# A change to a kernel

A Trainium2 kernel in Tile. Each change is traced through the code before it is run; then its result is given, and at the end why.

## The inputs

From the reference program:

~~~python
D_MODEL = 1024
BATCH = 1
SEQ = 2048
DEPTH = 2
DEC_BATCH = 8
DEC_SEQ = 4
PAST_LEN = 4096
PAGE_SIZE = 128
N_MIXERS = 2
N_ATTN_LAYERS = (DEPTH + N_MIXERS - 1) // N_MIXERS
N_RWKV_LAYERS = DEPTH // N_MIXERS
N_META = 16
RMS_EPS = 1e-6
A_HEADS = 16
A_KV_HEADS = 4
A_GROUP = A_HEADS // A_KV_HEADS
A_HEAD_DIM = 64
A_WIDTH = A_HEADS * A_HEAD_DIM
A_KV_WIDTH = A_KV_HEADS * A_HEAD_DIM
WINDOW = 128
BLOCK = 128
N_BUCKETS = 32
MAX_DISTANCE = 128
R_HEAD_DIM = 64
R_HEADS = D_MODEL // R_HEAD_DIM
R_WIDTH = R_HEADS * R_HEAD_DIM
DECAY_LORA = 64
ICLR_LORA = 64
GN_EPS = 64e-5
N_SHIFT_MIX = 6
kernel_name = "hybrid_swa_sink_rwkv7_step"
_drawn_inputs = setup_inputs
def setup_inputs(seed: int = 0) -> dict:
    key = jax.random.key(seed)
    ks = jax.random.split(key, 32)
    nrm = jax.random.normal
    f32 = jnp.float32
    NA, NR = N_ATTN_LAYERS, N_RWKV_LAYERS
    return {
        "x_prompt": nrm(ks[0], (BATCH, SEQ, D_MODEL), f32),
        "x_sample": nrm(ks[1], (DEC_BATCH, DEC_SEQ, D_MODEL), f32),
        "cache_win_k": nrm(ks[2], (NA, DEC_BATCH, min(WINDOW, PAST_LEN), A_KV_HEADS, A_HEAD_DIM), f32),
        "cache_win_v": nrm(ks[3], (NA, DEC_BATCH, min(WINDOW, PAST_LEN), A_KV_HEADS, A_HEAD_DIM), f32),
        "state_wkv": 0.3 * nrm(ks[4], (NR, DEC_BATCH, R_HEADS, R_HEAD_DIM, R_HEAD_DIM), f32),
        "state_shift": nrm(ks[5], (NR, DEC_BATCH, D_MODEL), f32),
        "meta_tokens": nrm(ks[6], (N_META, D_MODEL), f32),
        "rel_bias_table": 0.5 * nrm(ks[7], (N_BUCKETS, A_HEADS), f32),
        "norm_gain": 1.0 + 0.05 * nrm(ks[8], (DEPTH, D_MODEL), f32),
        "final_gain": 1.0 + 0.05 * nrm(ks[9], (D_MODEL,), f32),
        "attn_w_in": nrm(ks[10], (NA, D_MODEL, 2 * A_WIDTH + 2 * A_KV_WIDTH), f32) * D_MODEL ** -0.5,
        "attn_sinks": 0.5 * nrm(ks[11], (NA, A_HEADS), f32),
        "attn_w_out": nrm(ks[12], (NA, A_WIDTH, D_MODEL), f32) * A_WIDTH ** -0.5,
        "rwkv_mu": jax.random.uniform(ks[13], (NR, N_SHIFT_MIX, D_MODEL), f32),
        "rwkv_w_in": nrm(ks[14], (NR, 4, D_MODEL, R_WIDTH), f32) * D_MODEL ** -0.5,
        "rwkv_w0": -1.0 + 0.5 * nrm(ks[15], (NR, R_WIDTH), f32),
        "rwkv_w1": nrm(ks[16], (NR, D_MODEL, DECAY_LORA), f32) * D_MODEL ** -0.5,
        "rwkv_w2": 0.5 * nrm(ks[17], (NR, DECAY_LORA, R_WIDTH), f32) * DECAY_LORA ** -0.5,
        "rwkv_a0": 0.5 * nrm(ks[18], (NR, R_WIDTH), f32),
        "rwkv_a1": nrm(ks[19], (NR, D_MODEL, ICLR_LORA), f32) * D_MODEL ** -0.5,
        "rwkv_a2": 0.5 * nrm(ks[20], (NR, ICLR_LORA, R_WIDTH), f32) * ICLR_LORA ** -0.5,
        "rwkv_k_k": 0.85 + 0.05 * nrm(ks[21], (NR, R_WIDTH), f32),
        "rwkv_k_a": 1.0 + 0.05 * nrm(ks[22], (NR, R_WIDTH), f32),
        "rwkv_r_k": 0.1 * nrm(ks[23], (NR, R_HEADS, R_HEAD_DIM), f32),
        "rwkv_ln_gamma": 1.0 + 0.05 * nrm(ks[24], (NR, R_WIDTH), f32),
        "rwkv_ln_beta": 0.02 * nrm(ks[25], (NR, R_WIDTH), f32),
        "rwkv_w_out": nrm(ks[26], (NR, R_WIDTH, D_MODEL), f32) * R_WIDTH ** -0.5,
    }
def setup_inputs(seed=0):
    import zlib
    import numpy as np
    out = dict(_drawn_inputs(seed))
    spreads = {}
    factors = {'attn_sinks': 8.0, 'rwkv_k_k': 4.482, 'rwkv_ln_gamma': 2.707, 'rwkv_ln_beta': 6.633}
    for name, (base, spread) in spreads.items():
        noise = np.random.default_rng([zlib.crc32(name.encode()), seed]).standard_normal(out[name].shape)
        drawn = base * np.exp(spread * noise) if base else spread * noise
        out[name] = __import__('jax').numpy.asarray(drawn.astype(out[name].dtype))
    for name, factor in factors.items():
        out[name] = (out[name] * factor).astype(out[name].dtype)
    return out
~~~

## The kernel

This version passes the check below. Parts that the changes do not touch are left out, as marked.

~~~python
import math
from contextlib import ExitStack
import numpy as np
import concourse.bass as bass
import concourse.tile as tile
from concourse import mybir
from concourse._compat import with_exitstack
F32 = mybir.dt.float32
F16 = mybir.dt.float16
I32 = mybir.dt.int32
AF = mybir.ActivationFunctionType
ALU = mybir.AluOpType
# ... lines 13 to 15 left out
P = 128
D = 1024
KC = 8
NB = 8
# ... lines 20 to 24 left out
def tile_hybrid_step(ctx: ExitStack, tc: tile.TileContext, a, o, c):
    nc = tc.nc
    v_, s_, g_, t_ = nc.vector, nc.scalar, nc.gpsimd, nc.tensor
# ... lines 28 to 36 left out
        v_.scalar_tensor_tensor(out=out, in0=in0, scalar=scalar, in1=in1, op0=op0, op1=op1)
# ... lines 38 to 41 left out
    dramr = ctx.enter_context(tc.tile_pool(name="dramr", bufs=3, space=DRAM))
# ... lines 43 to 45 left out
    g_.memset(mhalf, -0.5)
# ... lines 47 to 57 left out
    def scratch(name, shape, dt=F32):
        return [dram.tile(shape(t), dt, name=f"{name}_{t}") for t in range(NT + 1)]
    y0_d = scratch("y0", lambda t: [P, 2, KC, ntok(t)], F16)
    h1_d = scratch("h1", lambda t: [ntok(t), D])
    v_d = scratch("v", lambda t: [ntok(t), 2, 512])
    def per_block(name, shape, dt=F32):
        return [dram.tile(shape(width[b]), dt, name=f"{name}_{b}") for b in range(len(blocks))]
# ... lines 65 to 74 left out
    def rms_scale(pool, x, n, junk):
# ... lines 76 to 78 left out
        g_.tensor_scalar(out=ms[:n], in0=ssq[:n], scalar1=1.0 / D, scalar2=1e-6, op0=ALU.mult, op1=ALU.add)
        rs = pool.tile([P, 1], F32, name="rs", bufs=2)
        tt(g_, rs[:n], ms[:n], mhalf[:n, 0:1], ALU.pow)
# ... lines 82 to 95 left out
    def dense_steps(ps, w, x):
        for kc in range(KC):
# ... lines 98 to 100 left out
            yield 0.64
    def load_block(wpool, stg, tag, pieces, shape, name, gain=None, wtag=None, late=False, **kw):
# ... lines 103 to 106 left out
        if gain is not None:
            stt(st, st, WSC, gain.broadcast_to([P] + shape), ALU.mult, ALU.mult)
            split(w[:, :, 0, :], w[:, :, 1, :], st)
        else:
# ... lines 111 to 113 left out
            else:
                act(st, st, scale=WSC)
                tt(g_, w[:, :, 1, :], st, w[:, :, 0, :], ALU.subtract)
# ... lines 117 to 121 left out
    w2h_d = dram.tile([P, 2, D], F16, name="w2h_d")
    w2l_d = dram.tile([66, 2, D], F16, name="w2l_d")
    def lora_factors(pool, tag):
        for q, (wn, bn) in enumerate((("rwkv_w2", "rwkv_w0"), ("rwkv_a2", "rwkv_a0"))):
            st = pool.tile([P, D], F32, name="w2st", tag=tag)
            dma(st[0:64], a[wn][0])
            dma(st[64:65], a[bn])
            sp = pool.tile([65, 2, D], F16, name="w2sp", tag=tag)
# ... lines 130 to 136 left out
        ch, kp = i // 4, i % 4
# ... lines 138 to 153 left out
    ws = wsx.enter_context(tc.tile_pool(name="ws", bufs=1, reuse_waits="tile"))
    with ExitStack() as ph:
        cs = ph.enter_context(tc.tile_pool(name="c0", bufs=1))
        wk = ph.enter_context(tc.tile_pool(name="wk0", bufs=1))
        pd = ph.enter_context(tc.tile_pool(name="pd0", bufs=2, space=PSUM))
        pa = ph.enter_context(tc.tile_pool(name="pa0", bufs=1, space=PSUM))
        big = ph.enter_context(tc.tile_pool(name="big0", bufs=4))
# ... lines 161 to 163 left out
        def load_x(t):
            n = ntok(t)
            x = big.tile([P, D], F32, name="x", tag="big")
            if t == 0:
                g_.memset(x[0:32], 0.0)
# ... lines 169 to 173 left out
        def prep(b):
            nb = width[b]
            xp = wk.tile([P, 2, KC, nb], F16, name="xp", tag="xp", bufs=1)
            for t in blocks[b]:
                n, off = ntok(t), place[t][1]
                x = load_x(t)
                xn = big.tile([P, D], F32, name="xn", tag="big")
# ... lines 181 to 222 left out
        v_.tensor_scalar(out=sinks, in0=sinks, scalar1=8.0, scalar2=None, op0=ALU.mult)
# ... lines 224 to 275 left out
        def softmax(s, rows, nh, w, sk):
            mx = wk.tile([P, 16], F32, name="mx", bufs=3)
            v_.tensor_reduce(out=mx[:rows, :nh], in_=s, axis=AX.X, op=ALU.max)
# ... lines 279 to 281 left out
            es = wk.tile([P, 16], F32, name="es", bufs=3)
            tt(v_, es[:rows, :nh], sk, mx[:rows, :nh], ALU.subtract)
            act(es[:rows, :nh], es[:rows, :nh], AF.Exp, scale=0.125)
# ... lines 285 to 287 left out
            tt(v_, sm[:rows, :nh], sm[:rows, :nh], es[:rows, :nh], ALU.add)
            v_.reciprocal(out=sm[:rows, :nh], in_=sm[:rows, :nh])
            tt(v_, s, s, sm[:rows, :nh].unsqueeze(2).broadcast_to([rows, nh, w]), ALU.mult)
        def store_y(t, y):
            n = ntok(t)
            yp = wk.tile([P, 2, KC, n], F16, name="yp", tag="yp", bufs=1)
            split(yp[:, 0], yp[:, 1], y)
            dma(y0_d[t], yp)
        def attend(t, kpair, koff, kprev, poff, vt, vprev, qp, gT, off):
            for gi in range(2):
                oT = pa.tile([P, 4, P], F32, name="oT", tag="oT", bufs=1)
                for half in range(2):
# ... lines 300 to 313 left out
                    tt(g_, ss, ss, bias[:, 4 * kv:4 * kv + 4, :], ALU.add)
# ... lines 315 to 349 left out
        def sample_attend(y0):
            sS = smp.tile([P, NB, 160], F32, name="sS")
            nmask = smp.tile([P, NB, 32], F32, name="nmask")
# ... lines 353 to 356 left out
            g_.memset(brow, 0.0)
            ssink = smp.tile([P, 1], F32, name="ssink")
            g_.memset(ssink, 0.0)
# ... lines 360 to 364 left out
            v_.tensor_copy(out=sS[:, :, 0:128], in_=cm[:, None, :].broadcast_to([P, NB, 128]))
            v_.tensor_copy(out=sS[:, :, 128:160], in_=nmask)
            for b in range(NB):
                nv = sS[:, b, 128 + 4 * b:132 + 4 * b]
                tt(v_, nv, nv, brow[:, 0:4], ALU.add)
            qS = smp.tile([P, NB, KC, 4], F32, name="qS")
# ... lines 371 to 381 left out
            for b in range(NB):
                dma(o["new_k_s"][0, b].rearrange("s h d -> s (h d)")[124:128, :], kts[4 * b:4 * b + 4])
                dma(o["new_v_s"][0, b].rearrange("s h d -> s (h d)")[124:128, :], vs0[4 * b:4 * b + 4])
            for b in range(NB):
# ... lines 386 to 400 left out
            softmax(sS, P, NB, 160, ssink[:, 0:1].broadcast_to([P, NB]))
            os_ = pa.tile([P, 8, 32], F32, name="oT", tag="oT", bufs=1)
            for b in range(NB):
# ... lines 404 to 418 left out
        smp = sx.enter_context(tc.tile_pool(name="smp", bufs=1))
# ... lines 420 to 422 left out
        for b in range(nblk):
# ... lines 424 to 426 left out
            else:
                w_o = [load_block(ws, big, "big", out_rows(kp, ch), [2, 512], f"wo{ch}{kp}", None, f"ws{ch * 4 + kp}", late=True) for ch in range(2) for kp in range(4)]
                w_r = [load_block(ws, big, "big", [(whole, rw[0][:, :, i * P:(i + 1) * P])], [KC, P], f"wr{i}", None,
                                  f"ws{8 + i}", late=True) for i in range(8)]
            if b == 0:
# ... lines 432 to 439 left out
                g_.memset(kprev, 0.0)
                v_.tensor_copy(out=kprev[:, :, :, 112:128], in_=kp[:, :, :, 16:32])
                vprev = smp.tile([P, 256], F32, name="vprev0")
                g_.memset(vprev, 0.0)
# ... lines 444 to 466 left out
        v_.tensor_copy(out=kt_o.rearrange("p (i c) -> p i c", i=2), in_=ktm[:, 0:2, :])
# ... lines 468 to 471 left out
    wp = wpx.enter_context(tc.tile_pool(name="w1", bufs=1, reuse_waits="tile"))
# ... lines 473 to 494 left out
    def load_consts():
# ... lines 496 to 499 left out
        w2h = wp.tile([P, 2, D], F16, name="w2h")
        dma(w2h, w2h_d)
        w2l = wp.tile([66, 2, D], F16, name="w2l")
        dma(w2l, w2l_d)
        k_k = vec("k_k", "rwkv_k_k")
        v_.tensor_scalar(out=k_k, in0=k_k, scalar1=-1.0, scalar2=None, op0=ALU.mult)
        k_a = vec("k_a", "rwkv_k_a")
        k_b = wp.tile([P, KC, 1], F32, name="k_b")
        v_.tensor_scalar(out=k_b, in0=k_a, scalar1=-0.5, scalar2=1.0, op0=ALU.mult, op1=ALU.add)
        k_h = wp.tile([P, KC, 1], F32, name="k_h")
        v_.tensor_scalar(out=k_h, in0=k_a, scalar1=0.5, scalar2=None, op0=ALU.mult)
# ... lines 511 to 523 left out
        for i in range(2):
            l2 = wp.tile([66, 2, 256], F16, name=f"l2_{i}")
            g_.memset(l2[64:66], 1.0)
# ... lines 527 to 529 left out
    with ExitStack() as ph:
        cs = ph.enter_context(tc.tile_pool(name="c1", bufs=1, reuse_waits="tile"))
        wk = ph.enter_context(tc.tile_pool(name="wk1", bufs=1, reuse_waits="tile"))
        big = ph.enter_context(tc.tile_pool(name="big1", bufs=4, reuse_waits="tile"))
        pd = ph.enter_context(tc.tile_pool(name="pd1", bufs=5, space=PSUM, reuse_waits="tile"))
        pm = ph.enter_context(tc.tile_pool(name="pm1", bufs=2, space=PSUM, reuse_waits="tile"))
        pl = ph.enter_context(tc.tile_pool(name="pl1", bufs=1, space=PSUM, reuse_waits="tile"))
        st_ = {"xlast": None}
        def stage1(b):
# ... lines 539 to 542 left out
            else:
                g_.memset(xn[:, :, 0:1], 0.0)
            for t in blocks[b]:
                n, off = ntok(t), place[t][1]
                yp = wk.tile([P, 2, KC, n], F16, name="yp", tag="yp", bufs=2)
                dma(yp, y0_d[t])
                h = big.tile([P, D], F32, name="h", tag="big")
                if t == 0:
                    g_.memset(h[0:32], 0.0)
# ... lines 552 to 555 left out
                for ch in range(2):
                    ps = pd.tile([P, 512], F32, name="pd", tag="pd")
                    dense_xs(ps[:n], lambda kc, part: w_o[ch * 4 + kc // 2][:, kc % 2, part, :],
                             lambda kc, part: yp[:, part, kc, :])
# ... lines 560 to 562 left out
                xs = big.tile([P, D], F32, name="xs", tag="big")
# ... lines 564 to 578 left out
        def shift_out(src, rows, dst):
            sh = big.tile([8, D], F32, name="sh", tag="big")
# ... lines 581 to 586 left out
        def delta(b, xn):
# ... lines 588 to 590 left out
            if b > 0:
                tt(g_, dx, xn[:, :, 0:nb], xc, ALU.subtract)
            else:
                st = big.tile([8, D], F32, name="sst", tag="big")
# ... lines 595 to 598 left out
                g_.memset(dx[:, :, 0:1], 0.0)
# ... lines 600 to 647 left out
        for b in range(nblk):
# ... lines 649 to 655 left out
            for _ in range(-(-8 // nblk)):
                if loads:
                    loads.pop(0)()
    with ExitStack() as ph:
        wk = ph.enter_context(tc.tile_pool(name="wk2", bufs=1, reuse_waits="tile"))
        wv = ph.enter_context(tc.tile_pool(name="wv", bufs=1, reuse_waits="tile"))
        pd = ph.enter_context(tc.tile_pool(name="pd2", bufs=6, space=PSUM, reuse_waits="tile"))
        pm = ph.enter_context(tc.tile_pool(name="pm2", bufs=2, space=PSUM, reuse_waits="tile"))
        c32 = lambda x: x.rearrange("p g (c j) -> p g c j", j=32)
        XM = 2
        def inputs(b):
# ... lines 667 to 674 left out
            if b > 0:
                tt(g_, dx, xn[:, :, 0:nb], xn[:, :, 1:nb + 1], ALU.subtract)
# ... lines 677 to 679 left out
        def runs(b):
            res = []
            for i, (t, off, n, kind) in enumerate(units):
                if t in blocks[b]:
                    res.append((i, place[t][1] + off, n, kind))
            return res
        def spans(b):
# ... lines 687 to 689 left out
            return [([i], off, n, kind) for i, off, n, kind in rs]
        def scaled(b, i0, ps, span, pes, sq, rkh):
            us, off, n, kind = span
            nch, c0 = n // 32, off // 32
# ... lines 694 to 698 left out
            W = 33 if kind != "s" else 32
            lw = wk.tile([P, 2, nch, W], F32, name="lw", tag="lw", bufs=1)
            aa = wk.tile([P, 2, n], F32, name="aa", tag="aa", bufs=1)
            if kind != "s":
                g_.memset(lw[:, :, :, 0], 0.0)
# ... lines 704 to 706 left out
            g_.tensor_scalar(out=Pt, in0=Pt, scalar1=DECAY, scalar2=DECAY, op0=ALU.mult, op1=ALU.add)
            lwf = lw.rearrange("p g c j -> p (g c j)")
            v_.tensor_tensor_scan(out=lwf, data0=rst0 if kind == "s" else rst[:, :2 * nch * 33], data1=lwf, initial=0.0,
# ... lines 710 to 713 left out
            if kind == "s":
# ... lines 715 to 719 left out
                v_.tensor_copy(out=pes[us[0]][:, gs], in_=lw[:, :, 0, 3:32:4])
            else:
                Pp = lw[:, :, :, 0:32]
                for x, i in enumerate(us):
# ... lines 724 to 726 left out
            tt(g_, kk, k, k_k[:, gs].broadcast_to([P, 2, n]), ALU.mult)
            act(sq[:, :, cols], kk, AF.Square)
            bk = ws.tile([P, 2, nch, 64], F32, name="bko", tag=f"ws{4 + (i0 // 2) % 2}")
            ar = ws.tile([P, nch, 2, 64], F32, name="aro", tag=f"ws{6 + (i0 // 2) % 2}")
# ... lines 731 to 735 left out
            tt(g_, k, aa, k, ALU.mult)
# ... lines 737 to 740 left out
            dma(bk_d[b][:, gs, c0:c0 + nch, :], bk)
            dma(ar_d[b][:, c0:c0 + nch, gs, :], ar)
            tt(g_, rkh[:, :, cols], r, k, ALU.mult)
# ... lines 744 to 747 left out
        def norms(b, hp):
# ... lines 749 to 756 left out
            for i, off, n, kind in runs(b):
# ... lines 758 to 766 left out
        for x, b in enumerate(order):
# ... lines 768 to 771 left out
            pes = {i: wk.tile([P, KC, 8 if kind == "s" else n // 32], F32, name="peo", tag=f"pe{x % 2}", bufs=2)
                   for x, (i, off, n, kind) in enumerate(runs(b))}
# ... lines 774 to 802 left out
            if follow is not None:
# ... lines 804 to 811 left out
                             lambda kc, part: prv[kc // 4][:, (kc // 2) % 2, part, kc % 2, off:off + n])
                    act(res[:n, :, 4 * ch:4 * ch + 4, :], ps[:n].rearrange("p (g e d) -> p e g d", e=2, d=64), scale=1.0 / WSC)
                dma(v_d[t].rearrange("n e x -> n (e x)"), res[:n].rearrange("p e g d -> p (e g d)"))
                for x in sums:
                    head_sums(hp, *x)
                sums = []
            norms(b, hp)
# ... lines 819 to 827 stand in the diff
        pf = ph.enter_context(tc.tile_pool(name="pf", bufs=2, space=PSUM, reuse_waits="tile"))
        pr = ph.enter_context(tc.tile_pool(name="pr", bufs=1, space=PSUM, reuse_waits="tile"))
        SQ = 1
        nbuf = {"L": 6, "BK": 4, "Z": 3}
        smk = cs.tile([P, 64], F32, name="smk")
        dma(smk, c["wmask"])
        smk_s = cs.tile([P, 64], F32, name="smk_s")
        dma(smk_s, c["wmask_s"])
        smk_a = cs.tile([P, 32], F32, name="smk_a")
        v_.tensor_copy(out=smk_a, in_=smk_s[:, 0:32])
        for i in range(2):
            g_.memset(smk[64 * i:64 * i + 32, 0:32], 0.0)
            g_.memset(smk_s[64 * i:64 * i + 32, 0:32], 0.0)
        bmk = cs.tile([P, NB], F32, name="bmk")
# ... lines 842 to 844 left out
        LSs = []
        for i in range(4):
            st = ls.tile([P, 2, KC, 64], F32, name=f"LS_{i}", tag=f"LS_{i}")
            for e, es_ in HS:
                g_.tensor_copy(out=st[es_, e], in_=ident[es_, None, es_].broadcast_to([64, KC, 64]))
            LSs.append(st)
        Zs = [ls.tile([P, 2, KC, 64], F32, name=f"Z_{i}", tag=f"Z_{i}") for i in range(nbuf["Z"])]
# ... lines 852 to 859 stand in the diff
            for i in range(8):
                w = ls.tile([P, 2, 2, 512], F16, name=f"{key}{i}", tag=f"{key}{i}")
                dma(w, wsp_d[m][i])
                dst.append(w)
        def late_consts():
            for dst, key in ((lng, "rwkv_ln_gamma"), (lnb, "rwkv_ln_beta")):
                gv = a[key].rearrange("o (g e d) -> o e g d", e=2, d=64)
                for e in range(2):
                    dma(dst[:, e], gv[:, e].broadcast_to([P, 8, 64]))
            dma(fg, a["final_gain"].rearrange("(o d) -> o d", o=1).broadcast_to([P, D]))
        class Unit:
            pass
        def begin(idx, t, off, n, kind):
            u = Unit()
            u.idx, u.t, u.off, u.n, u.kind = idx, t, off, n, kind
            u.nch = n // 32
            u.np = (u.nch + 1) // 2
            u.cols = slice(off, off + n)
            u.Z, u.LS = [], [None, None]
            u.blk, u.c0 = place[t][0], (place[t][1] + off) // 32
            return u
        def scores(u, c2):
            nch = u.nch
            mk = smk_s if u.kind == "s" else smk
            w = min(2, nch - 2 * c2)
            L = u.L[c2]
            c0 = u.c0 + 2 * c2
            for e, ps_ in HS:
                with tc.high_priority(offset=5000):
                    g_.memset(L[OS[e], e], 0.0)
                dma(L[ps_, e].rearrange("p c g x -> p (c g x)"), ar_d[u.blk][ps_, c0:c0 + w].rearrange("p c g x -> p (c g x)"))
            for half in range(2):
                hs = slice(half * 4, half * 4 + 4)
                BK = u.BK[half]
                ps = pz.tile([P, 4, 2, 64], F32, name="pz", tag="pz")
                for j in range(4):
                    for cc in range(w):
                        mm(ps[64 * cc:64 * cc + 64, j], BK[:, j, 2 * c2 + cc, :], L[:, :, cc, half * 4 + j, :], True, True)
                for cc in range(w):
                    r0 = 64 * cc
                    for e in range(2):
                        la = u.LAs[32 * (1 - e):32 * (1 - e) + 32, half, 2 * c2 + cc]
                        if u.kind == "s":
# ... lines 903 to 905 left out
                    for e in range(2):
                        tt(v_, L[OS[e], e, cc, hs, :], ps[r0:r0 + 64, :, e, :],
                           mk[r0:r0 + 64, None, :].broadcast_to([64, 4, 64]), ALU.mult)
        def inverse(u):
            nch = u.nch
            nl = nch * 16
            la_d = dramr.tile([2, nl // 2, 32, 32], F32, name="la_d", tag=f"la_d{nch}")
            tt_d = dramr.tile([32, 4, 4 * nch * 32], F32, name="tt_d", tag=f"tt_d{nch}")
# ... lines 914 to 923 stand in the diff
            X, XT = XX[:, 0], XX[:, 1]
            ln = wk.tile([P, 32], F32, name="ln", tag="ln", bufs=2)
            if nch < 4:
                g_.memset(LA, 0.0)
                g_.memset(ln, 1.0)
            for hh in range(2):
                dma(LA[hh * 64:hh * 64 + nl], la_d.rearrange("e l j i -> (e l) j i"))
                dma(ln[hh * 64:hh * 64 + nl], ln_d[u.idx].rearrange("q c g i -> (q c g) i"))
            tt(eng, LA, LA, ln.unsqueeze(2).broadcast_to([P, 32, 32]), ALU.mult)
            dma(X, c["laneid"])
            for j in range(16 if u.kind == "m" else 0, 31):
                cc, w = j // 2 + 1, 31 - j
                tt(eng, XT[:, :cc, :w], LA[:, j:j + 1, j + 1:].broadcast_to([P, cc, w]),
# ... lines 937 to 943 stand in the diff
            dma(TT[:, :nch].rearrange("p c g i -> p (c g i)"), tt_d.rearrange("k q x -> q k x"))
        def quad(e, gh):
            return 32 * (gh + 2 * (1 - e))
        def elementwise(u):
            u.pe = wk.tile([P, KC, 8 if u.kind == "s" else u.nch], F32, name="pe", tag="pe", bufs=4)
            dma(u.pe, pe_d[u.idx])
            if u.kind != "m":
                u.bont = wk.tile([P, 16], F32, name="bont", tag="bont", bufs=4)
                dma(u.bont[:u.n], bo_d[u.idx])
            u.BK = []
            for half in range(2):
                hs = slice(half * 4, half * 4 + 4)
                if u.kind == "p":
# ... lines 957 to 964 stand in the diff
            u.LAs = wk.tile([64, 2, u.nch, 4, 32], F32, name="LAs", tag="LAs", bufs=1)
# ... lines 966 to 976 stand in the diff
            inverse(u)
            yield 0.8
        Zcount = [0]
        def new_Z(u, ch):
            Z = Zs[Zcount[0] % nbuf["Z"]]
            Zcount[0] += 1
            for e in range(2):
                load_v(u, ch, e, Z)
            return Z
        def load_v(u, ch, e, Z):
            b0, r0 = OS[e].start, u.off + ch * 32
            dma(Z[b0 + 32:b0 + 64, e].rearrange("p g d -> p (g d)"), v_d[u.t][r0:r0 + 32, e, :])
        LScount = [0]
# ... lines 990 to 996 stand in the diff
            for half in range(2):
                hs = slice(half * 4, half * 4 + 4)
                ps = pk.tile([P, 4, 2, 64], F32, name="kt", tag="kt", bufs=1)
                for j in range(4):
                    t_.transpose(out=ps[:w * 64, j].rearrange("p e d -> p (e d)"),
                                 in_=u.BK[half][:, j, 2 * c2:2 * c2 + w, :].rearrange("p c x -> p (c x)"), identity=ident)
                for cc in range(w):
                    for e in range(2):
                        act(u.LS[c2][cc][OS[e], e, hs, :], ps[cc * 64:cc * 64 + 64, :, e, :])
        def solve(u, ch, Z, RU, R0s):
            for i in range(4):
                for gh in range(2):
                    for e in range(2):
                        q = slice(quad(e, gh), quad(e, gh) + 32)
                        m = mm(RU[q, 1, i, :], u.TT[q, ch, i, :], R0s[q, i, :], True, True)
            for gh in range(2):
                for e in range(2):
                    b0, q0 = OS[e].start, quad(e, gh)
                    last = act(Z[b0:b0 + 32, e, gh * 4:gh * 4 + 4, :], RU[q0:q0 + 32, 1])
            return m, last
        anchors = {}
        def released():
            st = ExitStack()
            for x in anchors.values():
                st.enter_context(tc.issue_after(x))
            return st
        def run(gen, budget=None):
            with released():
                while budget is None or budget > 0:
                    x = next(gen, None)
                    if x is None:
                        return
                    if budget is not None:
                        budget -= x
        def chain(u, ch):
            Z, L, LS = u.Z[ch], u.L[ch // 2][:, :, ch % 2], u.LS[ch // 2][ch % 2]
            RU = pr.tile([P, 2, 4, 64], F32, name="RU", tag="RU", bufs=1)
            for i in range(4):
                for gh in range(2):
                    for e in range(2):
                        gr, q0 = gh * 4 + i, quad(e, gh)
                        anchors["PE"] = mm(RU[q0:q0 + 32, 0, i, :], L[:, e, gr, 0:32], Z[:, e, gr, :], True, True)
            if ch + 1 < u.nch:
                Zn = new_Z(u, ch + 1)
                u.Z.append(Zn)
            elif u.next is not None:
                Zn = new_Z(u.next, 0)
                u.next.Z.append(Zn)
            else:
                Zn = None
            R0s = wk.tile([P, 4, 64], F32, name="R0s", tag="R0s", bufs=1)
            anchors["ACT"] = act(R0s, RU[:, 0])
            yield
            anchors["PE"], anchors["ACT"] = solve(u, ch, Z, RU, R0s)
            yield
            Sp = pr.tile([P, KC, 64], F32, name="Sp", tag="Sp", bufs=1)
            for gr in range(KC):
                for e, ps_ in HS:
                    anchors["PE"] = mm(Sp[ps_, gr, :], LS[:, e, gr, :], Z[:, e, gr, :], True, True)
            if Zn is None:
# ... lines 1057 to 1061 left out
        def outputs(u, ch):
            if ch == 0:
                u.Y = [pr.tile([P, KC, 64], F32, name=f"Y{e}", tag=f"Y{e}", bufs=1) for e in range(2)]
            for gr in range(KC):
                for e in range(2):
                    mm(u.Y[e][32 * ch:32 * ch + 32, gr, :], u.L[ch // 2][:, e, ch % 2, gr, 32:64],
                       u.Z[ch][:, e, gr, :], True, True)
        def sample_chain(u):
# ... lines 1070 to 1078 stand in the diff
                sl = sls[0]
# ... lines 1080 to 1086 stand in the diff
                act(ST.rearrange("p b v -> p (b v)"), ps.rearrange("p a b -> p (a b)"))
                return ST
            for gr in range(KC):
                ST = old_state(gr)
                Am = Ams[gr % 2]
                v_.memset(Am, 0.0)
                for e, ps_ in HS:
                    for b in range(NB):
                        av = Am[ps_, b].rearrange("p (x t) -> p x t", x=2)[:, :, 4 * b:4 * b + 4]
                        v_.tensor_copy(out=av, in_=L[ps_, e, gr].rearrange("p (x t) -> p x t", x=2)[:, :, 4 * b:4 * b + 4])
                ps = pz.tile([P, 512], F32, name="pz", tag="pz")
                for b in range(NB):
                    for e, ps_ in HS:
                        mm(ps[ps_, 0:64], Am[ps_, b, :], ST[ps_, b, :], b == 0, b == NB - 1)
                for e, ps_ in HS:
                    q0 = quad(e, gr // 4)
                    act(R0s[q0:q0 + 32, gr % 4, :], ps[e * 64:e * 64 + 32, 0:64])
                    act(ysum[:, e, gr, :], ps[e * 64 + 32:e * 64 + 64, 0:64])
                if gr % 2 == 1:
                    yield 0.8
            RU = pr.tile([P, 2, 4, 64], F32, name="RU", tag="RU", bufs=1)
            for gr in range(KC):
                for e in range(2):
                    q0 = quad(e, gr // 4)
                    mm(RU[q0:q0 + 32, 0, gr % 4, :], L[OS[e], e, gr, 0:32], Z[OS[e], e, gr, :], True, True)
            tt(v_, R0s, R0s, RU[:, 0], ALU.add)
            solve(u, 0, Z, RU, R0s)
            u.Y = []
            for e in range(2):
                ps = pz.tile([P, KC, 64], F32, name="pz", tag="pz")
                for gr in range(KC):
                    mm(ps[0:32, gr, :], L[OS[e], e, gr, 32:64], Z[OS[e], e, gr, :], True, True)
                tt(v_, ysum[:, e], ysum[:, e], ps[0:32], ALU.add)
                u.Y.append(ysum[:, e])
            u.Ys = ysum
            yield 0.8
            u.done = True
            for gr in range(KC):
                ST = old_state(gr)
                um = ums[gr % 2]
                for e in range(2):
                    tt(v_, um[OS[e]], Z[OS[e], e, gr, None, :].broadcast_to([64, NB, 64]),
                       bmk[OS[e]].unsqueeze(2).broadcast_to([64, NB, 64]), ALU.mult)
                Sp = pz.tile([P, NB, 64], F32, name="pz", tag="pz")
                for e, ps_ in HS:
                    mm(Sp[ps_].rearrange("p b v -> p (b v)"), LS[OS[e], e, gr, :],
                       um[OS[e]].rearrange("p b v -> p (b v)"), True, True)
                tt(v_, ST, ST, Sp, ALU.add)
                tt(v_, ST, ST, u.pe[:, gr, :].unsqueeze(2).broadcast_to([P, NB, 64]), ALU.mult)
                ps = pz.tile([P, 4, P], F32, name="pz", tag="pz")
# ... lines 1137 to 1140 left out
                for b2 in range(2):
                    for e in range(2):
                        dma(so[b2, :, gr, :, e], sl[b2 * 64:b2 * 64 + 64, :, e])
                if gr % 2 == 1:
                    yield 0.8
        def group_norm(u):
            n = u.n
# ... lines 1148 to 1154 stand in the diff
            bc = lambda x: x[:n].unsqueeze(2).broadcast_to([n, 16, 64])
            for e in range(2):
                v_.tensor_reduce(out=mean[:n, e * 8:e * 8 + 8], in_=u.Y[e][:n], axis=AX.X, op=ALU.add)
                yield 0.6
            v_.tensor_scalar(out=mean[:n], in0=mean[:n], scalar1=1.0 / 64, scalar2=None, op0=ALU.mult)
            for e in range(2):
                tt(v_, u.ytm[:n, e], u.Y[e][:n], mean[:n, e * 8:e * 8 + 8].unsqueeze(2).broadcast_to([n, 8, 64]), ALU.subtract)
                yield 0.6
            for e in range(2):
                ysq = wk.tile([P, 8, 64], F32, name="ysq", tag="ysq", bufs=SQ)
                act(ysq[:n], u.ytm[:n, e], AF.Square)
                v_.tensor_reduce(out=var[:n, e * 8:e * 8 + 8], in_=ysq[:n], axis=AX.X, op=ALU.add)
                yield 0.6
            with tc.high_priority(offset=5000):
                g_.tensor_scalar(out=var[:n], in0=var[:n], scalar1=1.0 / 64, scalar2=64e-5, op0=ALU.mult, op1=ALU.add)
                tt(g_, var[:n], var[:n], mhalf[:n], ALU.pow)
            tt(v_, y, y, bc(var), ALU.mult)
            yield 1.1
            yf = u.ytm[:n]
            tt(v_, yf, yf, lng[:n], ALU.mult)
            yield 1.1
            tt(v_, yf, yf, lnb[:n], ALU.add)
            yield 1.1
            for e in range(2):
                vt = wk.tile([P, 8, 64], F32, name="vt", tag="ysq", bufs=SQ)
                dma(vt[:n].rearrange("p g d -> p (g d)"), v_d[u.t][u.cols, e, :])
                tt(v_, vt[:n], vt[:n], u.bont[:n, 8 - e * 8:16 - e * 8].unsqueeze(2).broadcast_to([n, 8, 64]), ALU.mult)
                tt(v_, u.ytm[:n, e], u.ytm[:n, e], vt[:n], ALU.add)
                yield 1.2
        def gate(u, ch):
            n = u.n
            if ch == 0:
                u.yp = []
                bi, off = place[u.t]
                u.xg = wk.tile([P, KC // 2, 2, 2, n], F16, name="xg", tag="xg", bufs=1)
                dma(u.xg.rearrange("p q h u n -> p (q h u) n"),
                    xg_d[bi].rearrange("p q h u n -> p (q h u) n")[:, :, off + u.off:off + u.off + n])
            hs = slice(4 * ch, 4 * ch + 4)
            ps = pf.tile([P, 512], F32, name="pd", tag="pf")
            yield from dense_steps(ps[:n], lambda kc, part: w_g[ch * 4 + kc // 2][:, kc % 2, part, :],
                                   lambda kc, part: u.xg[:, kc // 2, part, kc % 2, :])
            gt = wk.tile([P, 512], F32, name="gt", tag="ysq", bufs=SQ)
            act(gt[:n], ps[:n], AF.Tanh, scale=0.5 / WSC)
            stt(gt[:n], gt[:n], 1.0, ps[:n], ALU.add, ALU.mult)
            g4 = gt[:n].rearrange("p (g e d) -> p g e d", e=2, d=64)
            tt(v_, g4, g4, u.ytm[:n, :, hs, :].rearrange("p e g d -> p g e d"), ALU.mult)
            yps = pf.tile([P, 4, n], F32, name="yps", tag="pf")
            for j in range(4):
                t_.transpose(out=yps[:, j, :], in_=gt[:n, j * P:(j + 1) * P], identity=ident[:n, :n])
            yp = wk.tile([P, 2, 4, n], F16, name="yp", tag="yp", bufs=2)
            act(yp[:, 0], yps, scale=1.0 / WSC)
            stt(yp[:, 1], yps, 1.0 / WSC, yp[:, 0], ALU.mult, ALU.subtract)
            u.yp.append(yp)
            yield 0.5
# ... lines 1209 to 1215 stand in the diff
            sl = slice(ch * 512, (ch + 1) * 512)
            ps = pf.tile([P, 512], F32, name="po", tag="pf")
            yield from dense_steps(ps[:n], lambda kc, part: w_o[ch * 4 + kc // 2][:, kc % 2, part, :],
                                   lambda kc, part: u.yp[kc // 4][:, part, kc % 4, :])
            stt(h1[:n, sl], ps[:n], 0.5 / WSC, h1[:n, sl], ALU.mult, ALU.add)
            sq = wk.tile([P, 512], F32, name="sq", tag="ysq", bufs=SQ)
            act(sq[:n], h1[:n, sl], AF.Square, accum_out=u.ssq[:n, ch:ch + 1])
            if ch == 1:
                ms = wk.tile([P, 2], F32, name="ms2", bufs=2)
                with tc.high_priority(offset=5000):
                    g_.tensor_scalar(out=ms[:n], in0=u.ssq[:n], scalar1=1.0 / D, scalar2=0.5e-6, op0=ALU.mult, op1=ALU.add)
                    tt(g_, ms[:n, 0:1], ms[:n, 0:1], ms[:n, 1:2], ALU.add)
                    tt(g_, ms[:n, 0:1], ms[:n, 0:1], mhalf[:n, 0:1], ALU.pow)
                stt(h1[:n], h1[:n], ms[:n, 0:1], fg[:n], ALU.mult, ALU.mult)
                if t == 0:
                    dma(o["y_sample"].rearrange("b t d -> (b t) d"), h1[:32])
                else:
                    dma(o["y_prompt"][0, (t - 1) * P:t * P, :], h1)
        us = [begin(i, *x) for i, x in enumerate(units[:-1])]
        for i, u in enumerate(us):
            u.next = us[i + 1] if i + 1 < len(us) else None
# ... lines 1237 to 1243 stand in the diff
            sample.Z.append(Z)
            keys(sample, 0)
            yield 0.8
            yield from sample_chain(sample)
        for u in us[1::-1]:
            for _ in elementwise(u):
                pass
        Z0 = new_Z(us[0], 0)
        for e, ps_ in HS:
            g_.memset(Z0[ps_, e], 0.0)
        us[0].Z.append(Z0)
# ... lines 1255 to 1274 stand in the diff
                norm = group_norm(us[i - 1])
                ew[0] = ew[1] = norm
                pe[2], pe[3] = gate(us[i - 1], 0), gate(us[i - 1], 1)
            ahead = elementwise(us[i + 2]) if i + 2 < len(us) else idle()
            for ch in range(u.nch):
                rec = chain(u, ch)
                next(rec)
                run(ew[ch], 1.2)
                run(pe[ch], 1.2)
                next(rec)
                run(ew[ch], 1.8)
                run(pe[ch], 1.9)
                next(rec, None)
                if ch == 1:
# ... lines 1289 to 1295 stand in the diff
                    if ch == 0 and u.np == 2:
                        keys(u, 1)
# ... lines 1298 to 1321 stand in the diff
        "rwkv_r_k", "rwkv_ln_gamma", "rwkv_ln_beta", "rwkv_w_out"]
def _consts():
    f = np.float32
    q = np.arange(P)[:, None]
    j = np.arange(P)[None, :]
    out = {"ident": np.eye(P, dtype=f), "flip": np.ascontiguousarray(np.eye(P, dtype=f)[::-1])}
    rel = (127 - np.arange(256)) % 128
# ... lines 1329 to 1340 left out
    b = np.arange(NB)
# ... lines 1342 to 1347 left out
    same = (jj[:, None] // 4 == t32[None, :] // 4).astype(f)
# ... lines 1349 to 1366 left out
def _outs(seq):
    return [("y_prompt", (1, seq, D)), ("y_sample", (8, 4, D)), ("new_k_p", (1, 1, 128, 4, 64)),
            ("new_v_p", (1, 1, 128, 4, 64)), ("new_wkv_p", (1, 1, 16, 64, 64)), ("new_shift_p", (1, 1, D)),
            ("new_k_s", (1, 8, 128, 4, 64)), ("new_v_s", (1, 8, 128, 4, 64)), ("new_wkv_s", (1, 8, 16, 64, 64)),
            ("new_shift_s", (1, 8, D))]
def build(inputs):
# ... lines 1373 to 1375 left out
    for name in _INS:
        x = np.ascontiguousarray(inputs[name])
        arrays["in_" + name] = x
        a[name] = nc.dram_tensor("in_" + name, x.shape, mybir.dt.from_np(x.dtype), kind="ExternalInput").ap()
    for name, x in _consts().items():
        x = np.ascontiguousarray(x)
        arrays["c_" + name] = x
        c[name] = nc.dram_tensor("c_" + name, x.shape, mybir.dt.from_np(x.dtype), kind="ExternalInput").ap()
    outs = _outs(inputs["x_prompt"].shape[1])
    for name, shape in outs:
        o[name] = nc.dram_tensor("out_" + name, shape, F32, kind="ExternalOutput").ap()
    with tile.TileContext(nc, schedule_with_timeline_sim=True) as tc:
        tile_hybrid_step(tc, a, o, c)
    return nc, arrays, ["out_" + name for name, _ in outs]
def kernel(**inputs):
    from concourse.bass_utils import run_bass_kernel_spmd
# ... lines 1392 to 1394 left out
~~~

## The check

Each version is built for the chip and then run in the instruction-level simulator with its race detector on. The run must end, and the outputs must be finite and agree with the reference within bounds. A version can fail by a data race, a semaphore race, a deadlock, NaN or inf, wrong values, a read of memory that it has not written, or a refusal by the build. The simulator fills memory that was never written with NaN and refuses most reads of bytes that still belong to an earlier tile. Tile gives a tile its slot at its first write; tiles of one tag take their slots in the order in which the code first writes them, while other ready work may be reordered; a deadlock over slots is found when the kernel is built. The race detector takes semaphore waits and drains, with what follows from them, as order. Queue order serves between TensorE's matmuls and transposes, except in the row-tile case below; on another engine it does not order a compute instruction's write after an earlier compute instruction's read, whatever the distance. It also counts as data races, when nothing orders them, two engines on one PSUM bank and 32-partition quadrant, reads included; two matmuls from different row tiles of one tiling mode into one bank and quadrant; and two Pool instructions in which different Q7 cores both read or both write the same 16 partitions, the cores being counted from each operand's start partition. A wait on an engine's compute instruction covers its earlier compute instructions. Most reads of SBUF or PSUM bytes last written under another tensor's name are refused, padding included.

## Change 1, to the kernel above

~~~diff
--- before.py
+++ after.py
@@ -819,9 +819,11 @@
     wpx.close()
     wsx.close()
     with ExitStack() as ph:
+        lt = ph.enter_context(tc.tile_pool(name="lt", bufs=1, reuse_waits="tile"))
+        es = ph.enter_context(tc.tile_pool(name="es", bufs=1, reuse_waits="tile"))
+        wl = ph.enter_context(tc.tile_pool(name="wl", bufs=1, reuse_waits="tile"))
+        wk = ph.enter_context(tc.tile_pool(name="wk3", bufs=1, reuse_waits="tile"))
         cs = ph.enter_context(tc.tile_pool(name="c3", bufs=1, reuse_waits="tile"))
-        es = ph.enter_context(tc.tile_pool(name="es", bufs=1, reuse_waits="tile"))
-        wk = ph.enter_context(tc.tile_pool(name="wk3", bufs=1, reuse_waits="tile"))
         ls = ph.enter_context(tc.tile_pool(name="ls", bufs=1, reuse_waits="tile"))
         pz = ph.enter_context(tc.tile_pool(name="pz", bufs=1, space=PSUM, reuse_waits="tile"))
         pk = ph.enter_context(tc.tile_pool(name="pk", bufs=1, space=PSUM, reuse_waits="tile"))
@@ -852,8 +854,8 @@
         for e in range(2):
             for i in range(nbuf["Z"]):
                 g_.memset(Zs[i][OS[e].start:OS[e].start + 32, e], 0.0)
-        lng = ls.tile([P, 2, 8, 64], F32, name="lng")
-        lnb = ls.tile([P, 2, 8, 64], F32, name="lnb")
+        lng = lt.tile([P, 2, 8, 64], F32, name="lng")
+        lnb = lt.tile([P, 2, 8, 64], F32, name="lnb")
         fg = ls.tile([P, D], F32, name="fg")
         w_g, w_o = [], []
         def load_w(m, dst, key):
@@ -914,10 +916,11 @@
             for e in range(2):
                 dma(la_d[e].rearrange("l j i -> j l i"),
                     u.LAs[32 * e:32 * e + 32].rearrange("p h c g i -> p (h c g) i"))
-            eng = g_ if u.kind == "p" else v_
+            eng = v_ if u.kind == "m" else g_
             if u.kind == "m":
-                LA = ls.tile([P, 32, 32], F32, name="LAm", tag="wg2")
-                XX = ls.tile([P, 2, 16, 32], F32, name="Xm", tag="wg3")
+                room = wl.tile([P, 2, 32 * 32], F32, name="roomm", tag="L", bufs=nbuf["L"])
+                LA = room[:, 0].rearrange("p (j i) -> p j i", i=32)
+                XX = room[:, 1].rearrange("p (a k i) -> p a k i", a=2, i=32)
             else:
                 LA = wk.tile([P, 32, 32], F32, name="LA", tag="LA")
                 XX = wk.tile([P, 2, 16, 32], F32, name="X", tag="X")
@@ -937,7 +940,7 @@
                    X[:, :cc, j:j + 1].broadcast_to([P, cc, w]), ALU.mult)
                 tt(eng, X[:, :cc, j + 1:], X[:, :cc, j + 1:], XT[:, :cc, :w], ALU.add)
             tt(eng, X, X, ln[:, None, :].broadcast_to([P, 16, 32]), ALU.mult)
-            u.TT = TT = (ls.tile([P, nch, 4, 32], F32, name="TTm", tag="wg4") if u.kind == "m" else
+            u.TT = TT = (wk.tile([P, nch, 4, 32], F32, name="TTs", tag="TTs") if u.kind != "p" else
                          wk.tile([P, nch, 4, 32], F32, name="TT", tag="TT", bufs=2))
             for hh in range(2):
                 dma(tt_d[hh:32:2].rearrange("k q (l i) -> (q l) k i", i=32), X[hh * 64:hh * 64 + nl])
@@ -957,8 +960,8 @@
                     BK = es.tile([P, 4, 4, 64], F32, name="BK", tag="BK", bufs=nbuf["BK"])
                 else:
                     if half == 0:
-                        u.BKs = (ls.tile([P, 2, 4, 1, 64], F32, name="BKm", tag="wg1") if u.kind == "m" else
-                                 ls.tile([P, 2, 4, 1, 64], F32, name="BKs", tag="wo1"))
+                        room = wl.tile([P, 2, 2 * KC * 64], F32, name="rooml", tag="L", bufs=nbuf["L"])
+                        u.BKs = room[:, 1, 0:512].rearrange("p (h g c x) -> p h g c x", h=2, g=4, c=1)
                     BK = u.BKs[:, half]
                 dma(BK, bk_d[u.blk][:, hs, u.c0:u.c0 + u.nch, :])
                 u.BK.append(BK)
@@ -966,11 +969,9 @@
             u.L = []
             for c2 in range(u.np):
                 if u.kind == "p":
-                    L = wk.tile([P, 2, 2, KC, 64], F32, name="L", tag="L", bufs=nbuf["L"])
-                elif u.kind == "m":
-                    L = ls.tile([P, 2, 1, KC, 64], F32, name="Lm", tag="wg0")
+                    L = wl.tile([P, 2, 2, KC, 64], F32, name="L", tag="L", bufs=nbuf["L"])
                 else:
-                    L = ls.tile([P, 2, 1, KC, 64], F32, name="Ls", tag="wo0")
+                    L = room[:, 0].rearrange("p (e c g x) -> p e c g x", e=2, c=1, g=KC)
                 u.L.append(L)
                 scores(u, c2)
                 yield 0.8
@@ -990,7 +991,7 @@
         def keys(u, c2):
             w = min(2, u.nch - 2 * c2)
             if u.kind == "s":
-                u.LS[c2] = [ls.tile([P, 2, KC, 64], F32, name="LSs", tag="wo7")]
+                u.LS[c2] = [u.room[:, 1]]
             else:
                 u.LS[c2] = [LSs[(LScount[0] + cc) % 4] for cc in range(w)]
                 LScount[0] += 2
@@ -1070,9 +1071,11 @@
             sw = a["state_wkv"][0].rearrange("(bp b2) (g e) v k -> b2 v g bp e k", b2=2, e=2)
             so = o["new_wkv_s"][0].rearrange("(bp b2) (g e) v k -> b2 v g bp e k", b2=2, e=2)
             Z, L, LS = u.Z[0], u.L[0][:, :, 0], u.LS[0][0]
-            ysum = wk.tile([32, 2, KC, 64], F32, name="ysum", tag="h1", bufs=1)
-            R0s = wk.tile([P, 4, 64], F32, name="R0s", tag="yp", bufs=2)
-            room = [ls.tile([P, 2, NB * 64], F32, name=f"room{i}", tag=f"wo{2 + i}") for i in range(4)]
+            ysum = wk.tile([32, 2, KC, 64], F32, name="ysum", tag="LA")
+            R0s = wk.tile([P, 4, 64], F32, name="R0s", tag="X")
+            room = [es.tile([P, 2, NB * 64], F32, name=f"room{i}", tag="BK", bufs=nbuf["BK"]) for i in range(2)]
+            r2 = wl.tile([P, 2, 2, NB * 64], F32, name="room2", tag="L", bufs=nbuf["L"])
+            room += [r2[:, 0], r2[:, 1]]
             STs, Ams, ums = [[room[x][:, i].rearrange("p (b v) -> p b v", b=NB) for i in range(2)] for x in range(3)]
             sls = [room[3][:, i].rearrange("p (a b c) -> p a b c", a=4, b=2) for i in range(2)]
             def old_state(gr):
@@ -1080,7 +1083,7 @@
                 for b2 in range(2):
                     for e in range(2):
                         dma(sl[b2 * 64:b2 * 64 + 64, :, e], sw[b2, :, gr, :, e])
-                ps = pz.tile([P, 4, P], F32, name="pz", tag="pz")
+                ps = pk.tile([P, 4, P], F32, name="kt", tag="kt", bufs=1)
                 for bp in range(4):
                     t_.transpose(out=ps[:, bp, :], in_=sl[:, bp].rearrange("p e k -> p (e k)"), identity=ident)
                 ST = STs[gr % 2]
@@ -1148,7 +1151,7 @@
             if u.kind == "s":
                 u.ytm = u.Ys
             else:
-                u.ytm = wk.tile([P, 2, 8, 64], F32, name="ytm", tag="ytm", bufs=1)
+                u.ytm = lt.tile([P, 2, 8, 64], F32, name="ytm", tag="ytm", bufs=1)
             y = u.ytm[:n].rearrange("p e g d -> p (e g) d")
             mean = wk.tile([P, 16], F32, name="mean", tag="mean", bufs=2)
             var = wk.tile([P, 16], F32, name="var", tag="var", bufs=2)
@@ -1209,7 +1212,7 @@
         def project_out(u, ch):
             n, t = u.n, u.t
             if ch == 0:
-                u.h1 = wk.tile([P, D], F32, name="h1", tag="h1", bufs=1)
+                u.h1 = lt.tile([P, D], F32, name="h1", tag="h1", bufs=1)
                 u.ssq = wk.tile([P, 2], F32, name="ssq2", bufs=2)
                 dma(u.h1[:n], h1_d[t] if t else h1_d[0][32:64])
             h1 = u.h1
@@ -1237,7 +1240,8 @@
         sample = begin(len(us), *units[-1])
         def sample_all():
             yield from elementwise(sample)
-            Z = ls.tile([P, 2, KC, 64], F32, name="Zs", tag="wo6")
+            sample.room = wl.tile([P, 2, 2, KC, 64], F32, name="rooms", tag="L", bufs=nbuf["L"])
+            Z = sample.room[:, 0]
             for e in range(2):
                 g_.memset(Z[OS[e].start:OS[e].start + 32, e], 0.0)
                 load_v(sample, 0, e, Z)
@@ -1255,20 +1259,11 @@
         keys(us[0], 0)
         late_consts()
         load_w(0, w_g, "wg")
+        load_w(1, w_o, "wo")
         background = sample_all()
-        next(background)
-        next(background)
-        def both(*gens):
-            for x in gens:
-                yield from x
         idle = lambda: iter(())
         for i, u in enumerate(us):
             pe, ew = [idle()] * 4, [idle()] * 4
-            if i < 2:
-                pe = [background] * 4
-            if i == 2:
-                pe[0] = both(group_norm(sample), gate(sample, 0), gate(sample, 1))
-                pe[1] = both(project_out(sample, 0), project_out(sample, 1))
             if i > 2:
                 pe[0], pe[1] = project_out(us[i - 2], 0), project_out(us[i - 2], 1)
             if i > 1:
@@ -1289,7 +1284,7 @@
                     run(ew[ch])
                 elif ch == 0:
                     run(ew[ch], 2.0)
-                run(pe[ch], 6.0 if i < 2 else None)
+                run(pe[ch])
                 with released():
                     if u.kind == "p":
                         outputs(u, ch)
@@ -1298,24 +1293,33 @@
                     if u.next is not None and ch == min(2, u.nch - 1):
                         keys(u.next, 0)
                     next(ahead, None)
+                if i + 2 >= len(us):
+                    run(background, 1.6)
             with released():
                 for _ in ahead:
                     pass
-            if i == 1:
-                run(background)
-                load_w(1, w_o, "wo")
         S = us[-1].S
-        so = wk.tile([64, KC, 2, 64], F32, name="so", tag="L", bufs=nbuf["L"])
+        so = wl.tile([64, KC, 2, 64], F32, name="so", tag="L", bufs=nbuf["L"])
         for hf in range(2):
             ps = pz.tile([P, 4, P], F32, name="pz", tag="pz")
             for j in range(4):
                 t_.transpose(out=ps[:64, j, :], in_=S[:, hf * 4 + j, :], identity=ident)
             act(so[:, hf * 4:hf * 4 + 4].rearrange("p g e k -> p g (e k)"), ps[:64])
         dma(o["new_wkv_p"][0, 0].rearrange("h v k -> v h k"), so.rearrange("v g e k -> v (g e) k"))
-        for g in (group_norm(us[-1]), project_out(us[-2], 0), project_out(us[-2], 1), gate(us[-1], 0), gate(us[-1], 1),
-                  project_out(us[-1], 0), project_out(us[-1], 1)):
-            for _ in g:
-                pass
+        def rest():
+            yield from group_norm(us[-1])
+            for ch in range(2):
+                yield from project_out(us[-2], ch)
+            yield from background
+            for x in (sample, us[-1]):
+                if x is sample:
+                    yield from group_norm(x)
+                for ch in range(2):
+                    yield from gate(x, ch)
+                for ch in range(2):
+                    yield from project_out(x, ch)
+        for _ in rest():
+            pass
 _INS = ["x_prompt", "x_sample", "cache_win_k", "cache_win_v", "state_wkv", "state_shift", "meta_tokens",
         "rel_bias_table", "norm_gain", "final_gain", "attn_w_in", "attn_sinks", "attn_w_out", "rwkv_mu",
         "rwkv_w_in", "rwkv_w0", "rwkv_w1", "rwkv_w2", "rwkv_a0", "rwkv_a1", "rwkv_a2", "rwkv_k_k", "rwkv_k_a",
~~~

### Trace

1. Hunks in order.
- Pools: new `lt` and `wl`; `wk`, `cs`, `es` reordered.
- `lng`, `lnb` move to `lt`.
- `inverse`: `eng` is `v_` only for kind m, so the sample goes to `g_`. The m unit's `LA` and `XX` become halves of `roomm` (tag L in `wl`).
- `TT` for m and s becomes `TTs` in `wk`.
- `BKs` and `L` of m and s share one `rooml` (tag L); the other `L` tiles move from `wk` to `wl`.
- `keys`: the sample's LS is `u.room[:, 1]`.
- `sample_chain`: `ysum` on tag LA, `R0s` on tag X, two rooms on tag BK, `room2` on tag L; `old_state` transposes into `kt`.
- `ytm` and `h1` move to `lt`.
- `sample_all`: `rooms` on tag L, Z in its first half.
- Driver: `w_o` loaded at once, no sample work at i<3, background run at i+2>=len(us), tail as `rest()`.

2. Shapes. An L tile is 2*2*8*64 = 2048 floats. `roomm` and `rooml` are 2*1024, `rooms` 2*2*8*64, `room2` 2*2*512: all 2048. `room[:, 1]` as `a=2, i=32` gives k=16, so XX is [P,2,16,32]. `BKs` takes 512 floats = 2*4*1*64, and `u.BKs[:, half]` is [P,4,1,64] as before. `room[:, 0]` with e=2, c=1, g=8 gives x=64. A BK tile is 4*4*64 = 1024 floats, equal to 2*512. `ysum` is 1024 floats per partition, the size of LA; `R0s` is 256 against X's 1024. All views fit and stay contiguous.

3. L slots at the start (6). `us[1::-1]` runs us[1] first: two L tiles. Then us[0] (m): `rooml`, then `roomm` in `inverse`. At i=0 `ahead` is elementwise(us[2]): two more. Total 2+1+1+2 = 6, with none freed. At i=1 us[3] needs two: `roomm`'s readers were the two DMAs to `tt_d` and its own arithmetic, and `rooml`'s last readers are keys(us[0],0) and the single chain trip of i=0. Both sets precede us[3] in the code. At i=2 us[4] takes us[1]'s two slots. A middle trip holds units i, i+1, i+2 = 6. No cycle.

4. L slots at the end. SEQ 2048 gives sixteen p tiles; with m, len(us) = 17 if each tile is one unit (the `units` line is left out). Background starts at i=15. After ch 0: us[15] 2, us[16] 2, `rooml` = 5. Two printed yields of 0.8 use the 1.6 budget. After ch 1: `rooms` is the sixth, and in the same run `sample_chain` begins with `room2`, the seventh. Can the seventh be served? us[15].L[0] serves ch 0 and 1. chain(us[15],1) and `outputs(u, 1)` are both traced before `run(background, 1.6)` at the bottom of that trip, so its slot frees without anything later. Live then: us[15].L[1], us[16] two, `rooml`, `rooms`, `room2` = 6. An extra unseen yield would only make `room2` later. `so` is allocated after the loop, when us[15] and us[16] are done. The fit is exact but acyclic.

5. BK slots (4). `room0` and `room1` are first written at i=15 ch 1. us[15]'s BK was last read by `keys(u, 1)` at ch 0; us[16]'s two live until i=16 ch 0. 2+2 = 4. No unit after us[16] asks for BK, and the sample's BK lies in `rooml`. Served.

6. LA, X, TTs. The last p inverse is us[16]'s, traced at i=14; the sample's own inverse follows, then `ysum` and `R0s`. Neither tag is asked for again, so holding `ysum` to the end blocks nobody. `TTs` has one slot: m's is read by `solve` at i=0, and the sample's is written at i=15. `LAs` has one slot too, and the sample is its last taker.

7. PSUM. The pools hold pz 1, pk 1, pf 2, RU, Sp, Y0, Y1: 8 banks, as before. `old_state`'s [P,4,P] is 512 floats, one bank. Could a one-slot tag be held across a yield? In `sample_chain` `kt` is drained by the `act` in `old_state`, `pz` by `act` or `tt` before each yield, and RU is opened, solved and drained by the ACT copy between two yields. In the main loop background runs after `next(rec, None)`, when chain has ended its use of RU. us[16]'s Y banks are read by `group_norm(us[-1])`, first in `rest`; the sample's Y are `ysum` views. Reusing RU from different row tiles is separated by its readers' semaphores. No conflict follows.

8. Reads before writes. Sample Z: `memset` fills 32 rows per e, `load_v` the other 32, `solve` the first 32; matmuls read `Z[OS[e], e]` only. LS: `keys` writes `OS[e], e`, and `sample_chain` reads `LS[OS[e], e, gr, :]`. Only those. L receives the memset, the DMA and the masked product. `um` is written on both halves; `Am` is memset whole. `R0s` is written on all four quadrants and all four indices before `tt(v_, R0s, ...)`. XT is read only where the line before wrote it; `LA` and `ln` are memset for nch<4. All under their own tile's name.

9. Engines. The sample's inverse on `g_` touches LA, X, XT, ln: SBUF only, and the Trainium skill bars GpSimd only from PSUM. The Q7 question: `g_.memset(LA, 0.0)` spans 128 partitions from 0, while `g_.memset(L[OS[e], e], 0.0)` on half 64 starts counting cores at 64. Can these meet unordered when a later L takes a `roomm` slot, the one case traced here, though the collision needs only the same 16 partitions and no shared slot? Between them stand the LA load, the Vector arithmetic and the DMA to `tt_d`; the release that a later L waits for follows those, and they waited on the memset. `rooms`' Z memsets start where L's do, so the cores agree. Tile's own dependency tracking on the reordered pools is not printed.

10. Other bounded tags. bont (4): at i=15 ch 0 us[14], 15, 16 and sample: 4; us[14]'s group norm started earlier in that trip and needs no new bont. pe: at most three at the end. yp (2): gate(us[15]) at i=16, then `project_out(us[-2])` precedes gate(sample), and project_out(sample) precedes gate(us[16]). h1 one at a time. ytm: us[16]'s is held while the sample uses `ysum`. xg: sample's ends before us[16]'s. ysq: no tile of it in the printed lines is held over a yield.

11. Coverage and values. project_out(us[i-2]) for i=3..16 covers us[1]..us[14]; `rest` does us[15], sample, us[16]. Group norm and gate for i=2..16 cover us[1]..us[15], the rest in `rest`. `w_o` is loaded before its first use at i=3. `yield from background` makes sure that the sample state is complete before its norm. `run` adds order edges only to earlier anchors.

12. Space. Old `wo` and `wg` aliases were at most 4 KiB, the weight size, so removing them frees nothing. Growth is `TTs`, 128 floats = 512 bytes; the rest moves between pools. The total cannot be formed from the printed lines.

13. Weighing: the riskiest access is `room2`, a seventh taker of six slots, closed by `outputs(u, 1)` being traced before `run(background, 1.6)`. The remaining risks are tight space and cross-phase pool reuse, neither shown to fail. The forecast is a pass.

Verdict before the run: it passes the check (chance of passing: 80 in 100).

### Result

The version passed the check.

## Why change 1 passed

A near version deadlocked:

~~~text
DeadlockException: Deadlock detected!
Tile h1_31806 (needed by I-31808, InstDMACopy from kernel.py::39) is waiting for a slot of tag 'h1' (without tag= or offset=, a tile's tag is its name) of pool 'lt' (bufs=1); all of that tag's slots are held by h1_31741.
Tile yp_31701 (needed by I-31702, InstActivation from kernel.py::33) is waiting for a slot of tag 'yp' (without tag= or offset=, a tile's tag is its name) of pool 'wk3' (bufs=2); all of that tag's slots are held by yp_31612, yp_31649.
If the tiles on a line above must be live at the same time, raise bufs= for their tag or give some of them another tag.
  line 1398, in kernel: nc, arrays, outs = build(inputs)
[cut]
~~~

From that version to this one:

~~~diff
--- before.py
+++ after.py
@@ -1250,9 +1250,4 @@
             yield 0.8
             yield from sample_chain(sample)
-            yield from group_norm(sample)
-            for ch in range(2):
-                yield from gate(sample, ch)
-            for ch in range(2):
-                yield from project_out(sample, ch)
         for u in us[1::-1]:
             for _ in elementwise(u):
@@ -1314,9 +1309,12 @@
         def rest():
             yield from group_norm(us[-1])
-            for x in (us[-2], us[-1]):
-                if x is us[-1]:
-                    for ch in range(2):
-                        yield from gate(x, ch)
-                    yield from background
+            for ch in range(2):
+                yield from project_out(us[-2], ch)
+            yield from background
+            for x in (sample, us[-1]):
+                if x is sample:
+                    yield from group_norm(x)
+                for ch in range(2):
+                    yield from gate(x, ch)
                 for ch in range(2):
                     yield from project_out(x, ch)
~~~

The easiest break is the order of the sample's tail work against `us[-1]`. Tag `yp` has two slots and `h1` one. Each `gate` call keeps a `yp`, and both `project_out` calls of a unit read both through `u.yp[kc // 4]`, so a unit's pair frees only after its second `project_out`.

The near version ran both gates of `us[-1]`, then `yield from background`, whose generator still held the sample's gates and projections. Likely mapping, since the message names tiles and not units: yp_31612 and yp_31649 are `us[-1]`'s, and yp_31701 is the sample's and waits for them. h1_31741 is the sample's and cannot finish without its `yp`. h1_31806, for `project_out(us[-1], 0)`, waits behind it. Only the two projections of `us[-1]`, this one and `project_out(us[-1], 1)`, would free the first pair, and their `po` tiles on tag `pf` are first written after the sample's, whose matmuls need its `yp`: a cycle.

The passing code ends `sample_all` at `yield from sample_chain(sample)`, and `for x in (sample, us[-1]):` completes gate and projection of one unit before the next unit's gates. `project_out(us[-2], ch)` comes before both and frees `us[15]`'s pair.

The deciding rule, that tiles of one tag are first written in code order and wait for a free slot, comes from the check's statement; the message shows it at work.

The trace in hindsight. The forecast was right. Step 10 decided it: "`project_out(us[-2])` precedes gate(sample), and project_out(sample) precedes gate(us[16])" is the order of the passing code; the near version kept its first half, and the absence of its second half deadlocked it. Step 13 ranked `room2` riskier; six L slots do suffice there, as step 4 counts.



Step 4's seventeen units rest on a left-out line, as it says; the sample yields that it counts up to `room2` are all printed, so its unseen yield does not exist there. Step 9 left Tile's tracking over reordered pools open, and step 12 could form no space total. The pass settles both for the build and simulator; a chip run was not run.

To carry over. When a generator holding a second unit's gate and projection is moved among another unit's, list for each bounded tag (`yp`, `h1`) who holds it at the resume point and whether its releasing reader comes after a tile that must wait for it.
